# A change to a kernel

A Trainium2 kernel in raw Bass. Each change is traced through the code before it is run; then its result is given, and at the end why.

## The inputs

From the reference program:

~~~python
D_MODEL = 1024
BATCH = 1
SEQ = 512
DEPTH = 2
N_META = 16
NORM_EPS = 1e-6
SSM_D_INNER = 2 * D_MODEL
SSM_HEAD_DIM = 64
SSM_HEADS = SSM_D_INNER // SSM_HEAD_DIM
SSM_GROUPS = 4
SSM_HEADS_PER_GROUP = SSM_HEADS // SSM_GROUPS
SSM_STATE = 128
SSM_CONV = 4
SSM_CHUNK = 256
SSM_CONV_DIM = SSM_D_INNER + 2 * SSM_GROUPS * SSM_STATE
SSM_IN_DIM = SSM_D_INNER + SSM_CONV_DIM + SSM_HEADS
SB_HEAD_DIM = 64
SB_HEADS = D_MODEL // SB_HEAD_DIM
SB_WIDTH = SB_HEADS * SB_HEAD_DIM
SB_Q_BLOCK = 128
D_FF = 256 * ((8 * D_MODEL // 3 + 255) // 256)
FFN_CONV = 3
HEAD_DIM = 64
FOX_HEADS = 8
RET_HEADS = 8
FOX_WIDTH = FOX_HEADS * HEAD_DIM
RET_WIDTH = RET_HEADS * HEAD_DIM
EVEN_MIX_WIDTH = FOX_WIDTH + RET_WIDTH
FOX_Q_BLOCK = 128
RET_CHUNK = 128
EVEN_SIZES = (FOX_WIDTH, FOX_WIDTH, FOX_WIDTH, FOX_HEADS, RET_WIDTH, RET_WIDTH, RET_WIDTH, EVEN_MIX_WIDTH)
EVEN_IN = sum(EVEN_SIZES)
EVEN_SPLITS = tuple(int(v) for v in np.cumsum(EVEN_SIZES)[:-1])
NSA_HEADS = 16
def setup_inputs(seed=0):
    out = dict(first_inputs(seed))
    for name, value in second_inputs(seed + 1).items():
        if name != "x":
            out[name + "_2"] = value
    return out
def setup_inputs(seed=0):
    import zlib
    import numpy as np
    out = dict(_drawn_inputs(seed))
    spreads = {}
    factors = {'kv_norm': 4.857,
     'sb_norm': 8.0,
     'ffn_norm': 2.926,
     'ffn_conv_b': 2.876,
     'even_b_f_2': 42.352,
     'even_gn_g_2': 2.894,
     'odd_norm_g_2': 3.478,
     'odd_b_gate_2': 7.019,
     'odd_pe_k_2': 8.0,
     'odd_pe_v_2': 3.523}
    for name, (base, spread) in spreads.items():
        noise = np.random.default_rng([zlib.crc32(name.encode()), seed]).standard_normal(out[name].shape)
        drawn = base * np.exp(spread * noise) if base else spread * noise
        out[name] = jnp.asarray(drawn.astype(out[name].dtype))
    for name, factor in factors.items():
        out[name] = (out[name] * factor).astype(out[name].dtype)
    return out
~~~

## The kernel

This version passes the check below. Parts that the changes do not touch are left out, as marked.

~~~python
from contextlib import ExitStack
import numpy as np
import concourse.bass as bass
from concourse import mybir
F32 = mybir.dt.float32
ACT = mybir.ActivationFunctionType
ALU = mybir.AluOpType
AX = mybir.AxisListType
P = 128
D = 1024
KD = D // P
META = 16
S = 512
L = META + S
LH = L // 2
SKIP = META - 2
L1 = L - SKIP
BANK = 512
# ... lines 19 to 21 left out
GROUPS = 4
# ... lines 23 to 31 left out
FOXH = 8
RETH = 8
# ... lines 34 to 37 left out
R = 4
SLOT = 2048
PIECES = 4
DK = FT // 2
FIRST = 3
WEIGHT_GAIN = {"sbv": "kv_norm", "sbk": "kv_norm", "sbq": "sb_norm"}
# ... lines 44 to 63 left out
def ssd_order():
    def projections(g):
        return [("B", g, 0), ("C", g, 0)] + [("x", g, j) for j in range(4)]
    def through(g, tiles):
        out = [("carry", g, 0)]
        then = [("z", g + 1, 0), ("bt", g + 1, 0)] if g + 1 < GROUPS else []
# ... lines 70 to 88 left out
        last = g == GROUPS - 1
# ... lines 90 to 119 left out
STREAM = [("ssd", len(SSD_UNITS)), ("ffn0a", 11), ("down0a", 8), ("ffn0b", 11), ("down0b", 8),
# ... lines 121 to 123 left out
          ("ev_z", 4), ("eout", 4),
          ("od_q", 4), ("od_kc", 1), ("od_vc", 1), ("od_ks", 1), ("od_kw", 1), ("od_vs", 1),
          ("od_vw", 1), ("od_z", 4), ("ck", 2), ("cv", 2), ("oout", 4)]
TILES = [("ssd", len(SSD_M)), ("ffn0a", 22), ("down0a", 8), ("ffn0b", 22), ("down0b", 8),
# ... lines 128 to 134 stand in the diff
SBU = 3 * SBH // 2
SBW = 1360
TOP = 17.0
# ... lines 138 to 144 stand in the diff
ODD_TILES = [[(0, 3, 0)], [(0, 2, 0), (0, 0, 384)], [(1, 3, 0)], [(1, 2, 0), (1, 0, 384)], [(0, 1, 0), (1, 1, 256)]]
def bases(pairs):
# ... lines 147 to 154 left out
H0 = {}
# ... lines 156 to 169 left out
def build(nc, x_in, stream, down, params_in, tables_in, out):
    ctx = ExitStack()
    with ctx:
        def sb(name, shape):
            return ctx.enter_context(nc.sbuf_tensor(name, shape, F32))
# ... lines 175 to 182 left out
        def sem(name):
            if name not in sems:
                sems[name] = ctx.enter_context(nc.semaphore(name))
            return sems[name]
# ... lines 187 to 189 left out
        uT, uT_at = sb_at("uT", [P, KD, L])
        sq = sb("sq", [P, 2, L])
        sd = sb("sd", [P, L])
        rstd = sd
        ARENA = 30864
        HS = 2
# ... lines 196 to 201 left out
        PC = ctx.enter_context(nc.psum_tensor("PC", [P, 2, BANK], F32))
        PD = ctx.enter_context(nc.psum_tensor("PD", [P, 2, BANK], F32))
# ... lines 204 to 229 left out
        def r32(ap, first=None):
            for at, cols, t in rounded[ap.tensor.name]:
                if at == first or first is None and at <= ap.offset < at + cols:
                    return bass.AP(tensor=t, offset=ap.offset - at if at else ap.offset,
                                   ap=((cols, P),) + tuple(ap.ap)[1:])
# ... lines 235 to 237 left out
        uhs = uh[:, :, 0:S]
# ... lines 239 to 242 left out
        def raw_slot(n):
            return ring[:, n % HS, :]
        def rest_slot(n):
            return ring[:, HS + n % HS, :]
        def high_slot(n):
            return arena[:, HRING + n % HS * SLOT:HRING + (n % HS + 1) * SLOT]
# ... lines 249 to 258 left out
        ident, ones = prm("ident"), prm("ones")
# ... lines 260 to 274 left out
        raw_ready = [sem(f"raw_ready{r}") for r in range(HS)]
# ... lines 276 to 302 left out
        def signal(eng, *what):
            eng.drain()
            for s in what:
                eng.sem_inc(s, 1)
# ... lines 307 to 319 left out
        ssd = carve([("Xs", 2, 4, L), ("YH", 4, L), ("Zs", 4, L), ("Bs", L), ("Cs", 2, L), ("acs", L), ("pick", 32),
                     ("dtT", 5, 32), ("acsT", 5, 32), ("w2", 5, 32), ("dC", 5, 32),
                     ("Btok", 5, P), ("Gm", 4, P), ("Gm0", 16), ("S", 4, 512), ("Dm", 2, 512), ("L0", HPG, 16),
                     ("raw", CONV - 1 + L), ("cv", 2, L), ("ea", 1), ("xdt", 5, 512), ("xw2", 4, 512),
                     ("GA", L)])
# ... lines 325 to 329 left out
        sums = PC[:, :, :].rearrange("p a b -> p (a b)")[:, V0:V0 + L]
# ... lines 331 to 355 left out
        def sb_out(j):
            return PD[:, :, :].rearrange("p a b -> p (a b)")[:, 2 * BANK - L:2 * BANK]
        vT = arena[:, sbm["W"].offset:sbm["W"].offset + KD * L].rearrange("p (k l) -> p k l", k=KD)
# ... lines 359 to 365 stand in the diff
            kind, _, part = MIX[n]
            ret = kind == "ret"
            tiles = ([(0, 0)], [(1, 0), (3, 384)], [(2, 0)]) if ret else ([(3, 0)], [(2, 0), (0, 384)], [(1, 0)])
            return [(a, at, S - P * a if ret else P * (a + 1)) for a, at in tiles[part]]
        def mix_x_of(n):
            return ev["X"][:, sum(mix_before(n)) % 4, :, :]
        def mix_s(n, e):
            return PS[n % 2][:, e * BANK:(e + 1) * BANK]
        od = carve([("q", 8, S), ("z", 8, S), ("A2", 2, NG, 16, CB + 2), ("ksd", NG, S), ("kwd", NG, S), ("vs", 4, 256), ("vw", 4, 256),
                    ("gates", 48, 4), ("cmp_bias", NH, P), ("h1", 2, P), ("h1v", 2, NG, 4, CB), ("kcmp", P),
                    ("hb", 4), ("mxc", 16), ("rsc", 16), ("cfc", 16), ("cg", NH, 4), ("nm", 4, 4), ("rs", 4, 4),
                    ("gap", 60), ("Vbd", NG, 256), ("PT", 2, 2, S), ("PTc", S)])
# ... lines 378 to 400 left out
        uv = uT[:, :, 0:S]
# ... lines 402 to 414 left out
        def _(sp):
            def load_stage(stage, n, first_unit=0):
# ... lines 417 to 420 left out
                def load(it, r, first):
# ... lines 422 to 429 left out
                    else:
# ... lines 431 to 442 left out
                        elif n_ >= R:
                            sp.wait_ge(ps_full, used_up(U0[stage] + r - R))
# ... lines 445 to 447 left out
                if stage == "ssd":
                    load(0, 1, True)
                    sp.dma_start(par[:, PAR_A:], params_in[:, PAR_A:]).then_inc(sem("loaded_b"), 16)
# ... lines 451 to 465 left out
            sp.dma_start(par[:, 0:PAR_A], params_in[:, 0:PAR_A]).then_inc(loaded, 16)
            sp.dma_start(raw_slot(0), stream[0:1, :, :].rearrange("a p n -> (a p) n")).then_inc(raw_ready[0], 16)
            for k in range(0, KD, 2):
# ... lines 469 to 476 stand in the diff
                            sp.wait_ge(sem("rt_x"), 3 * t)
                        else:
# ... lines 479 to 484 stand in the diff
                    for which, (raw, moved) in enumerate((("kc", 1), ("vc", 1), ("ks", 0), ("kw", 0))):
                        sp.wait_ge(sem("odk_full"), 2 * which + 2)
                        for gg in range(NG):
                            src = odr[raw][DH * (gg % 2):DH * (gg % 2) + DH, gg // 2, :]
                            if moved:
                                dst = od["A2"][:, which, gg, :, :].rearrange("p j c -> p (j c)")
                                w = CB + 2
                                sp.dma_start(dst[0:DH, :], src).then_inc(sem("dup"), 16)
                                sp.dma_start(dst[DH:P, 0:15 * w], src[:, w:16 * w]).then_inc(sem("dup"), 16)
                                sp.dma_start(dst[DH:P, 15 * w:15 * w + CB], src[:, 1:1 + CB]).then_inc(sem("dup"), 16)
                            else:
                                dst = od["ksd" if raw == "ks" else "kwd"][:, gg, :]
                                sp.dma_start(dst[0:DH, :], src).then_inc(sem("dup"), 16)
                                sp.dma_start(dst[DH:P, :], src).then_inc(sem("dup"), 16)
                if stage == "od_z":
                    sp.wait_ge(sem("dup"), 16 * 10 * NG)
# ... lines 501 to 503 left out
            for k in range(0, KD, 2):
                sp.wait_ge(sem("out_full"), k + 2)
                sp.dma_start(out.rearrange("p (k l) -> p k l", k=KD)[:, k:k + 2, :], uv[:, k:k + 2, :]).then_inc(stored, 16)
            sp.wait_ge(stored, 16 * KD // 2)
        @block.tensor
        def _(pe):
# ... lines 510 to 534 left out
            def project(stage, it, per, j, r, k_n, mcol, moving, high=None, ready=None, within=None, tile=None):
                if tile is None:
                    tile = ssd_tile(j) if stage == "ssd" else tile_of(stage, j)
                width = moving.shape[2]
                v0 = first_column(width)
                cut = lambda w: w[:, 0:k_n * (DK * P if k_n == DK else SLOT) // k_n].rearrange("p (k m) -> p k m", k=k_n)
                w = cut(rest_slot(H0[stage] + r) if high is not None else ring[:, slot_of(stage, r), :])
                for k in range(k_n):
                    if within and k == k_n - 1:
                        within()
                    if ready:
                        pe.wait_ge(ready[0], (ready[1][k] if isinstance(ready[1], list) else ready[1] + k) + 1)
                    for a, b in pieces(width):
                        out_, first, last_ = tile[:, v0 + a:v0 + b], k == 0, k == k_n - 1
                        if high is None:
                            last = mm(out_, w[:, k, mcol:mcol + P], moving[:, k, a:b], start=first, stop=last_)
                        else:
                            wh = cut(high_slot(H0[stage] + r))
                            last = three(out_, w[:, k, mcol:mcol + P], wh[:, k, mcol:mcol + P], moving[:, k, a:b],
                                         high[:, k, a:b], first, last_)
                return last
            def unit_ready(stage, it, r):
                if stage in RUN_OF:
                    done, value = rest_done(H0[stage] + r)
                    pe.wait_ge(done, it * R + value)
                else:
                    pe.wait_ge(w_ready[slot_of(stage, r)], 16 * it + 16 * (nth_plain(stage, r) // R + 1))
            def project_units(stage, units, moving, high=None, ready=None, within=None):
                first = units[0] if isinstance(units, range) else 0
                for r in units if isinstance(units, range) else range(units):
                    unit_ready(stage, 0, r)
                    for m in range(2):
                        acquire(pe, stage, 0, 2 * R, 2 * r + m)
                        new = r == first and m == 0
                        project(stage, 0, 2 * R, 2 * r + m, r, KD, m * P, moving, high, ready if new else None,
                                within if new else None).then_inc(ps_full, 1)
# ... lines 571 to 775 left out
            def sb_sums(u):
                def add(e, a, w, rhs):
# ... lines 778 to 818 left out
            project_units("wo", 4, ol[:, :, SKIP:], oh[:, :, SKIP:], (sem("oT_full"), 0))
# ... lines 820 to 827 left out
            for x in "fr":
                project_units(f"ev_q{x}", 2, uv, uhs, (u_full, U_BASE["even"]) if x == "f" else None,
                              (lambda: stats("even", S, True)) if x == "f" else None)
                project_units(f"ev_k{x}", 2, uv, uhs)
# ... lines 832 to 855 stand in the diff
                    for e in range(2):
                        rows = slice(DH * e, DH * e + DH)
                        q, k = ev["q"][rows, tile, :], ev["k"][rows, tile, :]
                        st, mv = (k[:, a * P:(a + 1) * P], q[:, a * P:S]) if ret else (q[:, a * P:(a + 1) * P], k[:, 0:w])
                        last = mm(mix_s(n, e)[:, at:at + w], st, mv, start=m == 0, stop=True, skip_group_check=m > 0)
                if not ret:
                    for e in range(2):
                        for a, at, w in mix_parts(n):
                            last = mm(mix_s(n, e)[:, at + w - P:at + w], ident_b[:, :], hidden_b[:, :], start=False,
                                      stop=True, skip_group_check=True)
                last.then_inc(sem("mix_s"), 1)
# ... lines 867 to 876 left out
            def fox_outputs(n):
# ... lines 878 to 881 left out
                if part == 0 and t:
                    pe.wait_ge(sem("y_raw"), 2 * t - 1)
# ... lines 884 to 890 left out
                if part == 2:
                    last.then_inc(sem("fo_full"), 1)
            def ret_outputs(n):
                _, t, part = MIX[n]
                pe.wait_ge(sem("rt_x"), mix_before(n)[1] + 1)
                if part == 0 and t:
                    pe.wait_ge(sem("gl_full"), t)
                for i, at, w in mix_parts(n):
                    for e in range(2):
                        last = mm(PD[DH * e:DH * e + DH, 1, i * P:S], ev["vr"][:, i, (2 * t + e) * DH:(2 * t + e + 1) * DH],
                                  mix_x_of(n)[:, e, at:at + w], start=part == 0, stop=True, skip_group_check=True)
                if part == 2:
                    last.then_inc(sem("ro_full"), 1)
# ... lines 904 to 915 stand in the diff
                        ret_outputs(n)
                    elif MIX[n][0] == "fox":
                        fox_transposes(n)
                if n + 3 < len(MIX):
# ... lines 920 to 929 stand in the diff
            pe.wait_ge(sem("wf_full"), 2)
# ... lines 931 to 943 left out
            for which, stage in enumerate(("ck", "cv")):
                for hid in range(2):
# ... lines 946 to 949 left out
                    for l2 in range(16):
# ... lines 951 to 958 stand in the diff
                    last = mm(PC[:, 0, 0:P], prm("wk2").rearrange("p (a m) -> p a m", a=2)[:, hid, :], od["h1"][:, hid, :],
# ... lines 960 to 962 left out
                pe.wait_ge(sem("zs_full"), 15)
# ... lines 964 to 968 left out
            def odd_scores(n):
                kind, t, u = ODD[n]
# ... lines 971 to 1010 left out
            def odd_outputs(n):
# ... lines 1012 to 1014 left out
                if n == 0:
                    pe.wait_ge(sem("od_full"), 5)
                    pe.wait_ge(sem("zs_full"), 16)
# ... lines 1018 to 1021 left out
                for branch, a, at, w in odd_tiles(n):
                    for b in range(a + 1):
                        for e in range(2):
                            last = mm(PD[DH * e:DH * e + DH, t % 2, a * P:(a + 1) * P],
                                      od["vw" if branch else "vs"][:, b, g * DH:(g + 1) * DH],
                                      od["PT"][:, f % 2, e, at + b * P:at + (b + 1) * P],
                                      start=u == 0 and t % 2 == 0 and b == 0, stop=True,
# ... lines 1029 to 1043 stand in the diff
                if n < len(ODD):
                    odd_transposes(n)
# ... lines 1046 to 1051 left out
            project_units("oout", 4, yl, yh, (sem("y_full"), 8))
            stats("last", S)
        @block.scalar
        def _(act):
            A = nc.scalar.activation
            act.wait_ge(loaded, 16)
            def hand_over(name, h, k, high=None):
                width = h.shape[2]
                act.wait_ge(h_upd, H_BASE[name] + k + 1)
                if high is not None:
                    A(r32(high[:, k, 0:width]), h[:, k, :], ACT.Copy, scale=gain_of(name, k)).then_inc(sem("uh_full"), 1)
# ... lines 1063 to 1096 left out
            def high_part(stage, it, r):
# ... lines 1098 to 1103 left out
                act.wait_ge(raw_ready[h % HS], it * (R // HS) * 16 + 16 * (h // HS + 1))
                if real in WEIGHT_GAIN:
                    for k in range(KD):
                        cols = slice(256 * k, 256 * k + 256)
                        last = A(r32(high_slot(h)[:, cols]), raw_slot(h)[:, cols], ACT.Copy,
                                 scale=prm(WEIGHT_GAIN[real])[:, k:k + 1])
                    last.then_inc(sem("high_full"), 1)
                else:
                    A(r32(high_slot(h)[:, 0:width]), raw_slot(h)[:, 0:width], ACT.Copy).then_inc(sem("high_full"), 1)
            def high_first(stage):
                for r in range(HS):
                    high_part(stage, 0, r)
            def high_next(stage, it, r):
                high_part(stage, it, r + HS)
            def watch(stage, n_tiles, per_unit, each=None):
                for r in range(n_tiles // per_unit):
                    tile_wait(act, stage, 0, n_tiles, (r + 1) * per_unit - 1)
                    high_next(stage, 0, r)
                    if each:
# ... lines 1123 to 1125 left out
            for k in range(KD):
                if k % 2 == 0:
                    act.wait_ge(sem(f"x_in{k // 2}"), 16)
                A(r32(uh[:, k, :]), hT[:, k, :], ACT.Copy, scale=prm("ssd_norm")[:, k:k + 1]).then_inc(sem("uh0_full"), 1)
                if k >= 2:
                    act.wait_ge(sem("sum_seen"), k - 1)
                A(sq[:, k % 2, :], hT[:, k, :], ACT.Square).then_inc(sem("square_full"), 1)
# ... lines 1133 to 1287 left out
            def silu_z(stage, z, base, n=8):
                for j in range(n):
                    act.wait_ge(sem("zs_full"), base + j + 1)
# ... lines 1291 to 1306 stand in the diff
                        for m, (a, at, w) in enumerate(mix_parts(n)):
                            x = mix_x_of(n)[:, e, at:at + w]
                            c = 2 * e + m
                            A(x, x, ACT.Exp, bias=ev["nm"][:, f % 4, c:c + 1], scale=-1.0,
                              accum_out=ev["rs"][:, f % 4, c:c + 1])
                        signal(act, sem("fx_e"))
            def fox_copy(n):
# ... lines 1314 to 1316 left out
                A(ev["PT"][:, f % 2, 1, 0:used], PC[:, 1, 0:used], ACT.Copy).then_inc(sem("fx_c1"), 1)
# ... lines 1318 to 1343 stand in the diff
            act.wait_ge(sem("g_full"), 1)
# ... lines 1345 to 1351 left out
            for which, stage in enumerate(("ck", "cv")):
                for hid in range(2):
# ... lines 1354 to 1361 left out
                    else:
                        A(od["h1v"][:, hid, 0, :, :], t[:, 0:CB].unsqueeze(1).to_broadcast([P, 4, CB]), ACT.Silu, bias=b_)
                        for g in range(1, NG):
# ... lines 1365 to 1374 stand in the diff
            nc.scalar.preload_act_table_set("natural_log_exp_and_others")
            def odd_exp(n):
# ... lines 1377 to 1382 left out
                for e in range(2):
                    for m, (_, _, at, w) in enumerate(odd_tiles(n)):
# ... lines 1385 to 1397 stand in the diff
                    return
                act.wait_ge(sem("ns_t"), 2 * f + 2)
# ... lines 1400 to 1406 stand in the diff
            for i in range(4):
                rows = slice(CB * i, CB * (i + 1))
                A(od["Vbd"][rows, :, i * DH:(i + 1) * DH], PD[rows, 0, 0:256].rearrange("p (g d) -> p g d", g=NG), ACT.Copy)
# ... lines 1410 to 1412 left out
            for n in range(len(ODD) + 3):
# ... lines 1414 to 1417 left out
                if n >= 3 and ODD[n - 3][0] == "pair" and ODD[n - 3][2] == 4:
                    t = ODD[n - 3][1]
                    act.wait_ge(sem("ny_raw"), t + 1)
                    A(r32(yh[:, t, :], 0), sq[:, t % 2, 0:S], ACT.Copy).then_inc(sem("ny_high"), 1)
# ... lines 1422 to 1426 left out
        def _(dve):
# ... lines 1428 to 1476 left out
            def scaled(stage, n, dst, width, scale=None, done=None, each=None, then=None, at=0):
                v0 = first_column(width)
                for j in range(n):
                    tile_wait(dve, stage, 0, 2, j)
                    t = tile_of(stage, j)[:, v0:v0 + width]
                    if scale is None:
                        V.tensor_tensor(dst[:, j, 0:width], t, rstd[:, 0:width], ALU.mult).then_inc(free_of(stage, j), 1)
                    else:
                        V.scalar_tensor_tensor(dst[:, j, 0:width], t, scale, rstd[:, at:at + width], ALU.mult, ALU.mult
                                               ).then_inc(free_of(stage, j), 1)
                    if each:
                        signal(dve, each)
                    if then:
                        then(j)
                if done:
                    signal(dve, done)
# ... lines 1493 to 1687 left out
            def gained_rest(n):
                stage, r = gained[n]
                dve.wait_ge(sem("high_full"), H0[stage] + r + 1)
                rest, raw, top = (slot(H0[stage] + r) for slot in (rest_slot, raw_slot, high_slot))
                for k in range(KD):
                    cut = slice(256 * k, 256 * k + 256)
# ... lines 1694 to 1711 left out
            def ffn_dve(i):
# ... lines 1713 to 1735 left out
                def scale(r, m):
# ... lines 1737 to 1791 left out
            scaled("sbq", 8, sbm["qT"][:, :, SKIP:], L1, DH ** -0.5, sem("qkv_full"),
                   then=lambda j: gained_rest(10 + j // 2) if j in (1, 3) else None, at=SKIP)
# ... lines 1794 to 1796 left out
                    V.tensor_scalar(sbm["A"][:, e, sb_zone(u)], sb_z(u, e), TOP, None, ALU.min).then_inc(sem("z_top"), 1)
# ... lines 1798 to 1800 left out
                    V.tensor_tensor(sbm["SP"][:, e, sb_zone(u)], sb_z(u, e), sbm["A"][:, e, sb_zone(u)], ALU.max
                                    ).then_inc(sem("sp_full2"), 1)
# ... lines 1803 to 1838 left out
            V.tensor_tensor_scan(ev["negc"][0:FOXH, :], fone, fl, 0.0, ALU.mult, ALU.add)
            signal(dve, sem("negc_full"))
            evacuate_v("ev_vf", 2, ev["vf"], done=sem("ev_full"))
            scaled("ev_qr", 4, ev["q"][:, 4:8, :], S, done=sem("ev_full"))
            scaled("ev_kr", 4, ev["k"][:, 4:8, :], S, done=sem("ev_full"))
# ... lines 1844 to 1846 left out
            def centred(t):
# ... lines 1848 to 1851 left out
                V.scalar_tensor_tensor(v3, total.unsqueeze(2).to_broadcast([P, RETH, DH]), -1.0 / DH, v3,
                                       ALU.mult, ALU.add).then_inc(sem("ev_full"), 1)
            def residual_stream(k):
                if k < 4:
# ... lines 1856 to 1867 stand in the diff
                    if part == 0:
                        dve.wait_ge(sem("decay_in"), 16 * (t + 1))
                    for i, at, w in mix_parts(n):
                        last = V.tensor_tensor(mix_x_of(n)[:, :, at:at + w],
                                               PS[n % 2].rearrange("p (e c) -> p e c", e=2)[:, :, at:at + w],
                                               ev["decay"][:, :, 0:w], ALU.mult)
# ... lines 1874 to 1885 stand in the diff
                if n >= len(MIX) or MIX[n][0] != "fox":
                    return
                f = mix_before(n)[0]
                r = ev["rs"][:, f % 4, 0:4] if len(mix_parts(n)) == 2 else ev["rs"][:, f % 4, 0:4:2]
                dve.wait_ge(sem("fx_e"), 2 * f + 2)
                V.reciprocal(r, r).then_inc(sem("fx_r"), 1)
# ... lines 1892 to 1896 left out
            def mix_low(c, k):
# ... lines 1898 to 1929 stand in the diff
            for x in ("kc", "vc"):
                V.memset(by_offset(odr[x])[:, :, :, CB:CB + 2], 0.0)
            signal(dve, sem("pad2"))
            scaled("od_q", 8, od["q"], S, DH ** -0.5, sem("od_full"))
# ... lines 1934 to 1952 left out
            def positions():
                dve.wait_ge(sem("dup"), 16 * 10 * NG)
                for which, pe_ in enumerate(("pe_k", "pe_v")):
                    for o in range(2):
                        last = V.tensor_copy(od["A2"][:, which, :, 0:16:2, CB + o],
                                             prm(pe_)[:, 8 * o:8 * o + 8].unsqueeze(1).to_broadcast([P, NG, 8]))
# ... lines 1959 to 1968 stand in the diff
                if n >= 4:
# ... lines 1970 to 2005 left out
            def odd_invert(n):
                if n >= len(ODD) or ODD[n][0] != "pair":
                    return
                f, _ = odd_before(n)
# ... lines 2010 to 2021 stand in the diff
            odd_x(2)
            dve.wait_ge(sem("z_full2"), 2)
            for n in range(len(ODD) + 4):
# ... lines 2025 to 2036 left out
                if n >= 2 and n - 2 < len(ODD) and ODD[n - 2][0] == "pair" and ODD[n - 2][2] == 4:
                    t = ODD[n - 2][1]
                    dve.wait_ge(sem("no_full"), t + 1)
                    V.tensor_tensor(sq[:, t % 2, 0:S], PD[:, t % 2, :], od["z"][:, t, :], ALU.mult).then_inc(sem("ny_raw"), 1)
# ... lines 2041 to 2051 left out
        def _(pool):
            G = nc.gpsimd
            pool.wait_ge(loaded, 16)
            def rest(h, width):
                low, raw, high = (slot(h) for slot in (rest_slot, raw_slot, high_slot))
                for a in range(0, width, width // PIECES):
                    cut = slice(a, a + width // PIECES)
                    last = G.tensor_tensor(r32(low[:, cut]), raw[:, cut], split(high[:, cut]), ALU.subtract)
                last.then_inc(sem("rest_full"), 1)
            def piece(h, n):
                low, raw, high = (slot(h) for slot in (rest_slot, raw_slot, high_slot))
                if n == 0:
                    pool.wait_ge(sem("high_full"), h + 1)
                cut = slice(SLOT // PIECES * n, SLOT // PIECES * (n + 1))
                last = G.tensor_tensor(r32(low[:, cut]), raw[:, cut], split(high[:, cut]), ALU.subtract)
                if n == PIECES - 1:
                    last.then_inc(sem("rest_full"), 1)
            def rests(first, last, skip=0, units=None):
                names = [stage for stage, _ in STREAM if stage in RUN_OF]
                for stage in names[names.index(first):names.index(last) + 1]:
                    if stage in WEIGHT_GAIN:
                        continue
                    width, n = width_of(stage), dict(STREAM)[stage]
                    a = skip if stage == first else 0
                    b = units if units and stage == last else n
                    def body(it, count):
                        for r in range(count):
                            pool.wait_ge(sem("high_full"), it * R + H0[stage] + r + 1)
                            rest(H0[stage] + r, width)
                    if (a, b) == (0, n):
                        steps(pool, n, R, body)
                    else:
                        for r in range(a, b):
                            pool.wait_ge(sem("high_full"), H0[stage] + r + 1)
                            rest(H0[stage] + r, width)
# ... lines 2087 to 2121 left out
            def sb_later(j, e, zone):
                sp_, u_ = sbm["SP"][:, e, :], sbm["U"][:, e, :]
                pool.wait_ge(sem("sp_full2"), 6 * j + 2 * zone + e + 1)
                if zone == 0:
# ... lines 2126 to 2131 left out
                    G.tensor_tensor(u_[:, 272:416], sp_[:, 128:272], u_[:, 0:144], ALU.add).then_inc(sem("later"), 1)
                else:
                    G.tensor_copy(u_[:, 416:544], sp_[:, 432:560])
                    pool.wait_ge(sem("later"), 4 * j + e + 1)
                    G.tensor_tensor(u_[:, 544:816], sp_[:, 560:832], u_[:, 144:416], ALU.add).then_inc(sem("later"), 1)
            for j in range(SBH // 2):
# ... lines 2138 to 2144 stand in the diff
                    for e in range(2):
                        if e == 0:
                            pool.wait_ge(sem("fx_r"), f + 1)
                        for m, (a, at, w) in enumerate(mix_parts(n)):
# ... lines 2149 to 2154 stand in the diff
                            prm("cmp_seen").rearrange("p (a c) -> p a c", a=4)[:, :, 0].unsqueeze(1).to_broadcast([P, NH, 4]),
                            ALU.mult)
# ... lines 2157 to 2163 left out
            for n, (kind, t, u) in enumerate(ODD):
# ... lines 2165 to 2176 left out
                for e in range(2):
                    for m, (b, a, at, w) in enumerate(odd_tiles(n)):
                        x, i = od_x[:, n % 4, e, at:at + w], 2 * e + m
                        last = G.tensor_scalar(x, x, od["rs"][:, n % 4, i:i + 1],
# ... lines 2181 to 2187 stand in the diff
                if 16 <= f < 16 + HS * PIECES:
                    piece(H0["oout"] + (f - 16) // PIECES, (f - 16) % PIECES)
            rests("oout", "oout", skip=HS)
# ... lines 2191 to 2195 left out
def pack(i):
# ... lines 2197 to 2199 left out
    units = []
# ... lines 2201 to 2216 left out
    ev = i["even_w_in_2"][0]
# ... lines 2218 to 2220 left out
    od = i["odd_w_in_2"][0]
# ... lines 2222 to 2306 left out
~~~

## The check

Each version is built for the chip and then run in the instruction-level simulator with its race detector on. The run must end, and the outputs must be finite and agree with the reference within bounds. A version can fail by a data race, a semaphore race, a deadlock, NaN or inf, wrong values, a read of memory that it has not written, or a refusal by the build. The simulator fills memory that was never written with NaN and refuses most reads of bytes that still belong to an earlier tile.

## Change 1, to the kernel above

~~~diff
--- before.py
+++ after.py
@@ -128,7 +128,7 @@
          ("sbv", 8), ("sbk", 8), ("vt", 5), ("sbq", 8), ("wo", 8),
          ("ffn1a", 22), ("down1a", 8), ("ffn1b", 22), ("down1b", 8),
          ("ev_qf", 4), ("ev_kf", 4), ("ev_f", 1), ("ev_vf", 8), ("ev_qr", 4), ("ev_kr", 4), ("ev_vr", 8),
-         ("ev_z", 8), ("eout", 8),
+         ("ev_z", 6), ("eout", 8),
          ("od_q", 8), ("od_g", 1), ("od_kc", 2), ("od_vc", 2), ("od_ks", 2), ("od_kw", 2),
          ("od_vs", 4), ("od_vw", 4), ("od_z", 6), ("ck", 2), ("cv", 2), ("oout", 8)]
 SPLIT_RUNS = [("ssd", "od_z"), ("oout", "oout")]
@@ -138,7 +138,7 @@
 CW = CB + 1
 A2W = 16 * CB + 32
 MIX = [(kind, t, part) for t in range(RETH // 2)
-       for kind, part in (("sums", 0), ("fox", 0), ("ret", 0), ("fox", 1), ("ret", 1), ("ret", 2), ("fox", 2))]
+       for kind, part in (("fox", 0), ("ret", 0), ("fox", 1), ("ret", 1), ("ret", 2), ("fox", 2))]
 ODD = [part for t in range(NH // 2)
        for part in [("pair", t, 0), ("pair", t, 1)] + ([("blocks", t // 2, 0)] if t % 2 == 0 else []) +
        [("pair", t, u) for u in range(2, 5)]]
@@ -359,7 +359,9 @@
         ev = carve([("q", 8, S), ("k", 8, S), ("vf", 4, S), ("vr", 4, S), ("z", 8, S), ("negc", S),
                     ("decay", 2, S), ("go", S), ("gd", S), ("mean", P), ("nm", 4, 4), ("rs", 4, 4), ("X", 4, 2, S),
                     ("PT", 2, 2, S)])
-        mix_sums = uT[:, :, :].rearrange("p k l -> p (k l)")[:, 0:4 * S].rearrange("p (n e c) -> p n e c", n=2, e=2)
+        mix_sums = uT[:, :, :].rearrange("p k l -> p (k l)")[:, 0:8 * S].rearrange("p (h c) -> p h c", h=8)
+        def mix_sums_of(h):
+            return (ev["go"], ev["gd"])[h] if h < 2 else mix_sums[:, h, :]
         def mix_before(n):
             return tuple(sum(kind == of for kind, _, _ in MIX[:n]) for of in ("fox", "ret"))
         def mix_parts(n):
@@ -469,8 +471,16 @@
                 sp.dma_start(hT[:, k:k + 2, :].rearrange("p k l -> p (k l)"), x_in[:, k * L:(k + 2) * L]
                              ).then_inc(sem(f"x_in{k // 2}"), 16)
             for stage, n in STREAM:
-                load_stage(stage, n, 1 if stage in ("ssd", "od_z") else 0)
+                load_stage(stage, 2 if stage == "eout" else n, 1 if stage in ("ssd", "od_z") else 0)
                 if stage in ("ev_z", "eout"):
+                    for h in range(0, 2) if stage == "ev_z" else range(2, FOXH):
+                        if h == 0:
+                            sp.wait_ge(sem("negc_full"), 1)
+                        elif h == 2:
+                            sp.wait_ge(sem("late_z"), 2)
+                        row = ev["negc"][h:h + 1, :]
+                        sp.dma_start(mix_sums_of(h), row.unsqueeze(1).to_broadcast([1, P, S])
+                                     ).then_inc(sem("negc_in"), 16)
                     for t in range(0, 1) if stage == "ev_z" else range(1, 4):
                         at = TABLES["decay"][0] + 2 * S * t
                         if t:
@@ -479,6 +489,8 @@
                             sp.wait_ge(h_upd, H_BASE["even"] + KD)
                         sp.dma_start(ev["decay"].rearrange("p a b -> p (a b)"), tables_in[:, at:at + 2 * S]
                                      ).then_inc(sem("decay_in"), 16)
+                if stage == "eout":
+                    load_stage("eout", 4, 2)
                 if stage == "od_vw":
                     load_stage("od_z", 1)
                     sp.wait_ge(sem("pad2"), 1)
@@ -832,24 +844,20 @@
                 if x == "f":
                     forget("ev_f")
                 tokens_major(f"ev_v{x}", 2, uv, uhs, S)
-            project_units("ev_z", 4, uv, uhs)
+            project_units("ev_z", 3, uv, uhs)
+            def late_gate(stage, m):
+                if m == 0:
+                    unit_ready(stage, 0, 3)
+                project(stage, 0, 2 * R, 6 + m, 3, KD, m * P, uv, uhs, tile=PD[:, m, :]).then_inc(sem("late_z"), 1)
             def mix_scores(n):
                 kind, t, part = MIX[n]
                 if n >= 2:
                     other, t_ = MIX[n - 2][0:2]
                     fox, ret = mix_before(n - 2)
-                    if other == "sums":
-                        pe.wait_ge(sem("nb_full"), 2 * t_ + 2)
-                    elif other == "fox":
+                    if other == "fox":
                         pe.wait_ge(sem("fx_x"), fox + 1)
                     else:
                         pe.wait_ge(sem("rt_x"), ret + 1)
-                if kind == "sums":
-                    for e in range(2):
-                        h = 2 * t + e
-                        mm(mix_s(n, e), ident[0:FOXH, h:h + 1].to_broadcast([FOXH, P]), ev["negc"][0:FOXH, :],
-                           start=True, stop=True).then_inc(sem("nb_ps"), 1)
-                    return
                 ret = kind == "ret"
                 tile = 4 + t if ret else t
                 for m, (a, at, w) in enumerate(mix_parts(n)):
@@ -904,12 +912,15 @@
             def group_mean(t):
                 pe.wait_ge(sem("go_full"), t + 1)
                 mm(PD[:, 1, :], ev["mean"], ev["go"], start=True, stop=True).then_inc(sem("gm_full"), 1)
+            late_gate("ev_z", 0)
             pe.wait_ge(sem("ev_full"), 9)
-            pe.wait_ge(sem("negc_full"), 1)
             for n in range(2):
                 acquire(pe, "eout", 0, 2, n)
-            for n in range(3):
+            for n in range(2):
                 mix_scores(n)
+            late_gate("ev_z", 1)
+            mix_scores(2)
+            pe.wait_ge(sem("zs_full"), 8)
             for n in range(len(MIX) + 1):
                 if n < len(MIX):
                     if MIX[n][0] == "ret":
@@ -920,10 +931,8 @@
                     mix_scores(n + 3)
                 if n and MIX[n - 1][0] == "fox":
                     fox_outputs(n - 1)
-                if n == len(MIX) - 1:
-                    group_mean(n // 7)
-                if n and n % 7 == 0 and n < len(MIX):
-                    group_mean(n // 7 - 1)
+                if n % 6 == 5:
+                    group_mean(n // 6)
             project_units("eout", 4, yl, yh, (sem("y_full"), [2 * k if k < 4 else 2 * k - 7 for k in range(KD)]))
             project_units("od_q", 4, uv, uhs, (u_full, U_BASE["odd"]), lambda: stats("odd", S, True))
             acquire(pe, "od_g", 0, 2, 0)
@@ -951,8 +960,6 @@
                         last = mm(t[:, 0:NG * CW].rearrange("p (g c) -> p g c", g=NG), w[:, l2, :],
                                   od["A2"][:, which, :, 2 * l2 % 16, l2 // 8:l2 // 8 + CW], start=l2 == 0, stop=l2 == 15)
                     last.then_inc(ps_full, 1)
-            def late_gate(m):
-                project("od_z", 0, 2 * R, 6 + m, 3, KD, m * P, uv, uhs, tile=PD[:, m, :]).then_inc(sem("late_z"), 1)
             def compressed():
                 pe.wait_ge(sem("h1_full"), 2)
                 for hid in range(2):
@@ -1029,15 +1036,14 @@
                                       skip_group_check=True)
                 if u == 4:
                     last.then_inc(sem("no_full"), 1)
-            unit_ready("od_z", 0, 3)
-            late_gate(0)
+            late_gate("od_z", 0)
             for n in range(2):
                 acquire(pe, "oout", 0, 2, n)
             pe.wait_ge(sem("od_full"), 3)
             for n in range(2):
                 odd_scores(n)
             compressed()
-            late_gate(1)
+            late_gate("od_z", 1)
             pe.wait_ge(sem("od_full"), 4)
             odd_scores(2)
             for n in range(len(ODD) + 1):
@@ -1291,16 +1297,21 @@
                     A(z[:, j, :], z[:, j, :], ACT.Silu)
                     if j % 2:
                         high_next(stage, 0, j // 2)
-            silu_z("ev_z", ev["z"], 0)
-            signal(act, sem("z_full2"))
+            def late_silu(z, base, j):
+                act.wait_ge(sem("zs_full"), base + j + 1)
+                A(z[:, j, :], z[:, j, :], ACT.Silu)
+            def high_piece(h, n):
+                if n == 0:
+                    act.wait_ge(raw_ready[h % HS], 16 * (h // HS + 1))
+                cut = slice(SLOT // PIECES * n, SLOT // PIECES * (n + 1))
+                last = A(r32(high_slot(h)[:, cut]), raw_slot(h)[:, cut], ACT.Copy)
+                if n == PIECES - 1:
+                    last.then_inc(sem("high_full"), 1)
+            silu_z("ev_z", ev["z"], 0, 6)
+            late_silu(ev["z"], 0, 6)
             nc.scalar.preload_act_table_set("natural_log_exp_and_others")
             def mix_ahead(n):
-                kind, t, part = MIX[n]
-                if kind == "sums":
-                    for e in range(2):
-                        act.wait_ge(sem("nb_ps"), 2 * t + e + 1)
-                        A(mix_sums[:, t % 2, e, :], mix_s(n, e), ACT.Copy).then_inc(sem("nb_full"), 1)
-                if kind == "fox":
+                if MIX[n][0] == "fox":
                     f = mix_before(n)[0]
                     act.wait_ge(sem("fx_x"), f + 1)
                     for e in range(2):
@@ -1318,26 +1329,31 @@
             def mix_high(c, k):
                 act.wait_ge(sem("y_raw"), c + 1)
                 A(r32(yh[:, k, :], 0), sq[:, c % 2, 0:S], ACT.Copy).then_inc(sem("y_high"), 1)
-            for n in range(3):
-                mix_ahead(n)
+            mix_ahead(0)
+            late_silu(ev["z"], 0, 7)
+            signal(act, sem("z_full2"))
+            nc.scalar.preload_act_table_set("natural_log_exp_and_others")
+            mix_ahead(2)
             for n in range(len(MIX) + 4):
-                t = n // 7
+                t = n // 6
                 if n < len(MIX) and MIX[n][0] == "fox":
                     fox_copy(n)
                 if n + 3 < len(MIX):
                     mix_ahead(n + 3)
-                if n % 7 == 6:
+                if n % 6 == 4 and n < len(MIX):
                     act.wait_ge(sem("gd_full"), t + 1)
                     A(ev["go"], ev["gd"], ACT.Square).then_inc(sem("go_full"), 1)
-                if n and n % 7 == 0:
-                    act.wait_ge(sem("gm_full"), t)
+                if n % 6 == 5:
+                    act.wait_ge(sem("gm_full"), t + 1)
                     A(ev["go"], PD[:, 1, :], ACT.Ln, bias=prm("gn_eps")).then_inc(sem("gl_full"), 1)
-                    act.wait_ge(sem("gl_full"), t)
+                    act.wait_ge(sem("gl_full"), t + 1)
                     A(ev["go"], ev["go"], ACT.Exp, scale=-0.5).then_inc(sem("gr_full"), 1)
-                if n >= 7 and n % 7 == 2:
+                if n >= 6 and n % 6 == 1:
                     mix_high(2 * t - 2, t - 1)
-                if n >= 7 and n % 7 == 3:
+                if n >= 6 and n % 6 == 2:
                     mix_high(2 * t - 1, 3 + t)
+                if 6 <= n < 6 + PIECES:
+                    high_piece(H0["eout"] + 1, n - 6)
             watch("eout", 8, 2, lambda k: hand_over("odd", h2, k, uhs))
             deviation("odd", S, True)
             watch("od_q", 8, 2)
@@ -1365,10 +1381,7 @@
                             A(od["h1v"][:, hid, g, :, :], t[:, CW * g:CW * g + CB].unsqueeze(1).to_broadcast([P, 4, CB]),
                               ACT.Silu, bias=b_)
                     signal(act, free_of(stage, hid), sem("h1_full"))
-            def late_silu(j):
-                act.wait_ge(sem("zs_full"), 8 + j + 1)
-                A(od["z"][:, j, :], od["z"][:, j, :], ACT.Silu)
-            late_silu(6)
+            late_silu(od["z"], 8, 6)
             act.wait_ge(sem("cmp_out"), 1)
             A(od["kcmp"], PC[:, 0, 0:P], ACT.Copy)
             signal(act, sem("od_full"))
@@ -1385,13 +1398,6 @@
                         x, i = od_x[:, n % 4, e, at:at + w], 2 * e + m
                         A(x, x, ACT.Exp, bias=od["nm"][:, n % 4, i:i + 1], scale=-1.0, accum_out=od["rs"][:, n % 4, i:i + 1])
                     signal(act, sem("ns_e"))
-            def high_piece(h, n):
-                if n == 0:
-                    act.wait_ge(raw_ready[h % HS], 16 * (h // HS + 1))
-                cut = slice(SLOT // PIECES * n, SLOT // PIECES * (n + 1))
-                last = A(r32(high_slot(h)[:, cut]), raw_slot(h)[:, cut], ACT.Copy)
-                if n == PIECES - 1:
-                    last.then_inc(sem("high_full"), 1)
             def odd_copy(n):
                 f, c = odd_before(n)
                 if ODD[n][0] == "blocks":
@@ -1400,7 +1406,7 @@
                 A(od["PT"][:, f % 2, 1, :], PC[:, 1, :], ACT.Copy).then_inc(sem("ns_c1"), 1)
             for n in range(2):
                 odd_exp(n)
-            late_silu(7)
+            late_silu(od["z"], 8, 7)
             signal(act, sem("z_full2"))
             act.wait_ge(sem("cmp_out"), 2)
             act.wait_ge(sem("vbd_zero"), 1)
@@ -1856,12 +1862,13 @@
                     centred(k)
                 V.scalar_tensor_tensor(h2[:, k, :], h2[:, k, :], prm("final_norm")[:, k:k + 1], sq[:, 1, 0:S],
                                        ALU.mult, ALU.mult)
-            scaled("ev_z", 8, ev["z"], S, each=sem("zs_full"), then=residual_stream)
-            dve.drain()
+            scaled("ev_z", 6, ev["z"], S, each=sem("zs_full"), then=residual_stream)
+            def late_z(z, of, m):
+                dve.wait_ge(sem("late_z"), of + m + 1)
+                V.tensor_tensor(z[:, 6 + m, :], PD[:, m, :], rstd[:, 0:S], ALU.mult)
+                signal(dve, sem("zs_full"))
             def mix_x(n):
                 kind, t, part = MIX[n]
-                if kind == "sums":
-                    return
                 f, r = mix_before(n)
                 dve.wait_ge(sem("mix_s"), f + r + 1)
                 if kind == "ret":
@@ -1874,12 +1881,12 @@
                     last.then_inc(sem("rt_x"), 1)
                     return
                 if part == 0:
-                    dve.wait_ge(sem("nb_full"), 2 * t + 2)
+                    dve.wait_ge(sem("negc_in"), 32 * (t + 1))
                 for e in range(2):
                     for m, (a, at, w) in enumerate(mix_parts(n)):
                         c = 2 * e + m
                         V.tensor_tensor_reduce(out=mix_x_of(n)[:, e, at:at + w], in0=mix_s(n, e)[:, at:at + w],
-                                               in1=mix_sums[:, t % 2, e, 0:w], scale=-1.0, scalar=3e38, op0=ALU.add,
+                                               in1=mix_sums_of(2 * t + e)[:, 0:w], scale=-1.0, scalar=3e38, op0=ALU.add,
                                                op1=ALU.min, accum_out=ev["nm"][:, f % 4, c:c + 1])
                 signal(dve, sem("fx_x"))
             def mix_invert(n):
@@ -1898,32 +1905,38 @@
                 dve.wait_ge(sem("y_high"), c + 1)
                 V.tensor_tensor(r32(yl[:, k, :], 0), sq[:, c % 2, 0:S], split(yh[:, k, :], 0), ALU.subtract
                                 ).then_inc(sem("y_full"), 1)
-            for n in range(3):
+            late_z(ev["z"], 0, 0)
+            residual_stream(6)
+            for n in range(2):
                 mix_x(n)
-            mix_invert(1)
-            dve.wait_ge(sem("z_full2"), 1)
-            for n in range(len(MIX) + 5):
-                t = n // 7
+            mix_invert(0)
+            late_z(ev["z"], 0, 1)
+            mix_x(2)
+            residual_stream(7)
+            dve.drain()
+            for n in range(len(MIX) + 4):
+                t = n // 6
                 if n < len(MIX) and MIX[n][0] == "fox":
                     fox_copy(n)
+                if n % 6 == 4 and n < len(MIX):
+                    dve.wait_ge(sem("ro_full"), t + 1)
+                    V.tensor_copy(ev["gd"], PD[:, 1, :]).then_inc(sem("gd_full"), 1)
+                if n >= 6 and n % 6 == 1:
+                    dve.wait_ge(sem("z_full2"), 1)
+                    dve.wait_ge(sem("fo_full"), t)
+                    V.tensor_tensor(sq[:, 0, 0:S], PD[:, 0, :], ev["z"][:, t - 1, :], ALU.mult).then_inc(sem("y_raw"), 1)
                 if n + 3 < len(MIX):
                     mix_x(n + 3)
                 mix_invert(n + 2)
-                if n % 7 == 5 and t < RETH // 2:
-                    dve.wait_ge(sem("ro_full"), t + 1)
-                    V.tensor_copy(ev["gd"], PD[:, 1, :]).then_inc(sem("gd_full"), 1)
-                if n >= 7 and n % 7 == 1:
-                    dve.wait_ge(sem("fo_full"), t)
-                    V.tensor_tensor(sq[:, 0, 0:S], PD[:, 0, :], ev["z"][:, t - 1, :], ALU.mult).then_inc(sem("y_raw"), 1)
-                if n >= 7 and n % 7 == 2:
+                if n >= 6 and n % 6 == 1:
                     dve.wait_ge(sem("gr_full"), t)
                     y = sq[:, 1, 0:S]
                     V.scalar_tensor_tensor(y, ev["gd"], prm("gn_g")[:, t - 1:t], ev["z"][:, 3 + t, :], ALU.mult, ALU.mult)
                     dve.drain()
                     V.tensor_tensor(y, y, ev["go"], ALU.mult).then_inc(sem("y_raw"), 1)
-                if n >= 7 and n % 7 == 3:
+                if n >= 6 and n % 6 == 2:
                     mix_low(2 * t - 2, t - 1)
-                if n >= 7 and n % 7 == 4:
+                if n >= 6 and n % 6 == 3:
                     mix_low(2 * t - 1, 3 + t)
             residual("eout", "odd", h2, uv, uhs)
             inverse("odd", S, True)
@@ -1959,10 +1972,6 @@
                 last.then_inc(sem("pe_in"), 1)
             scaled("od_z", 6, od["z"], S, each=sem("zs_full"),
                    then=lambda j: positions() if j == 4 else None)
-            def late_z(m):
-                dve.wait_ge(sem("late_z"), m + 1)
-                V.tensor_tensor(od["z"][:, 6 + m, :], PD[:, m, :], rstd[:, 0:S], ALU.mult)
-                signal(dve, sem("zs_full"))
             def odd_x(n):
                 kind, t, u = ODD[n]
                 dve.wait_ge(sem("ns_s"), n + 1)
@@ -2010,12 +2019,12 @@
                 r = od["rs"][:, n % 4, 0:4] if len(odd_tiles(n)) == 2 else od["rs"][:, n % 4, 0:4:2]
                 dve.wait_ge(sem("ns_e"), 2 * f + 2)
                 V.reciprocal(r, r).then_inc(sem("ns_r"), 1)
-            late_z(0)
+            late_z(od["z"], 2, 0)
             for n in range(2):
                 odd_x(n)
             for n in range(2):
                 odd_invert(n)
-            late_z(1)
+            late_z(od["z"], 2, 1)
             V.memset(od["Vbd"][:, :, :], 0.0)
             signal(dve, sem("vbd_zero"))
             dve.wait_ge(sem("loaded_b"), 32)
@@ -2138,7 +2147,7 @@
                 for zone in range(2):
                     for e in range(2):
                         sb_later(j, e, zone)
-            rests("wo", "eout", skip=HS, units=HS)
+            rests("wo", "eout", skip=HS, units=1)
             for n in range(len(MIX)):
                 if MIX[n][0] == "fox":
                     f = mix_before(n)[0]
@@ -2149,6 +2158,8 @@
                             x, c = mix_x_of(n)[:, e, at:at + w], 2 * e + m
                             last = G.tensor_scalar(x, x, ev["rs"][:, f % 4, c:c + 1], prm("ones")[:, 0:1], ALU.mult, ALU.mult)
                         last.then_inc(sem("fx_p"), 1)
+                if 10 <= n < 10 + PIECES:
+                    piece(H0["eout"] + 1, n - 10)
             rests("eout", "od_z", skip=HS)
             pool.wait_ge(sem("gates_full"), 1)
             G.tensor_tensor(od["cg"], od["gates"].rearrange("p (h b) a -> p h b a", b=3)[:, :, 0, :],
@@ -2181,7 +2192,7 @@
                                                od["gates"][:, 6 * t + 3 * e + 1 + b, a:a + 1], ALU.mult, ALU.mult)
                     last.then_inc(sem(f"ns_p{e}"), 1)
                 if (t, u) == (0, 1):
-                    pool.wait_ge(sem("late_z"), 2)
+                    pool.wait_ge(sem("late_z"), 4)
                     odd_tables(1)
                 if u == 0 and 1 <= t < NH // 2 - 1:
                     odd_tables(t + 1)
~~~

### Trace

1. Hunks in order.
   - TILES: `ev_z` goes from 8 to 6 tiles.
   - MIX: "sums" goes, leaving 6 entries per t and 24 in all.
   - `mix_sums` becomes 8 rows of S in uT, and heads 0 and 1 use `ev["go"]` and `ev["gd"]`.
   - SP: eout loads are split 2 + 2, with eight broadcast DMAs of `negc` rows on `negc_in` between them.
   - PE: `late_gate` for ev_z into PD banks 0 and 1. The `nb_ps` matmuls go and group_mean moves to n % 6 == 5.
   - ACT: `late_silu` and `high_piece` move up, and eout unit 1's high part is done in pieces at n = 6..9.
   - DVE: `late_z`, the `negc_in` wait, and new loop phases.
   - Pool: eout units=1, pieces at n = 10..13, and late_z wait 4.

2. uT bounds. uT holds KD*L = 8*528 = 4224 words per partition and `0:8*S` is 4096, so it fits. uv, the moving operand of late_gate, overlaps those words. The h >= 2 rows wait `sp.wait_ge(sem("late_z"), 2)`, and late_z reaches 2 only on completion of late_gate m=1, the last uv read before the mix. Overwriting uT is ordered.

3. go and gd as landing rows. Head 0 waits `negc_full` 1, which follows the scan. `mix_x(5)`, the last fox part of t=0, runs at DVE n=2. DVE writes gd at n=4, and ACT squares into go after `gd_full` 1. Both overwrites follow the reads.

4. Startup order, looking for a cycle. PE: late_gate 0, scores 0 and 1, late_gate 1, scores 2 (waits fx_x 1). DVE: late_z 0, mix_x 0 and 1, mix_invert 0 (fx_e 2), late_z 1, mix_x 2. ACT: silu 0..6, mix_ahead(0) (fx_x 1, gives fx_e 2), silu 7. SP sends heads 0 and 1 before asking for late_z 2, and decay t=0 follows them ahead of the eout loads. No cycle.

5. Weights. ACT's silu_z with 6 tiles gives high parts of ev_z units 2 and 3 and eout unit 0. Unit 3 is ready for late_gate without help from the mix. Eout unit 1 gets its high pieces at ACT n = 6..9, and Pool waits `high_full` for it at n=10. `rests(..., units=1)` covers eout unit 0 and `rests("eout", ..., skip=HS)` resumes at 2, so each unit is served once. SP loads eout 2 and 3 after the decay tables. Those tables need only rt_x 3, 6, 9, reached by mix work that does not use eout 2 and 3. The counts agree.

6. PD reuse. late_gate writes banks 0 and 1, and `pe.wait_ge(sem("zs_full"), 8)` stands before the output loop, after both DVE reads. Earlier PD users in the left-out lines cannot be judged.

7. Group norm at t=0. ro_full 1 comes from ret_outputs(4). DVE n=4 copies to gd, ACT n=4 squares, PE n=5 takes the mean, and ACT n=5 waits gm_full 1 and writes go. DVE n=7 reads gd and go, and the next gd write is n=10. The last t has its mean at n=23, gated products at DVE n=25, ACT mix_high at 25 and 26, and mix_low at 26 and 27. The ranges of 28 reach all of them.

8. fox output. fox_outputs(6) asks `y_raw` 1 at PE n=7. DVE gives it at n=7, now before mix_x(10), after fo_full 1 from PE n=6. The scores PE needs before that wait for mix_x 7, done at DVE n=4. It closes.

9. Shared counts of `late_z` and `zs_full`. ev_z brings late_z to 2 and zs_full to 8. od_z uses offset `of`=2 and base 8, and Pool's 4 means both od_z gates. These match.

10. The `negc_in` semaphore. Does `dve.wait_ge(sem("negc_in"), 32 * (t + 1))` name particular DMAs? SP issues h=0,1 in the ev_z pass, then h=2..7 in one run: the only wait in that run is at `elif h == 2`, with nothing between h=3 and h=4. The total is 8*16 = 128. At t=1 DVE waits for 64, meaning heads 0..3, while heads 4..7 may be in flight and can add another 64.

11. Could queue order save that? One queue does not give completion order. The Trainium skill's page on DMA says up to 16 engines post their +1 separately and that two in-flight DMAs sharing a semaphore let a later one's early completions fill an earlier one's count. So 64 can be met with head 3 incomplete and parts of head 4 counted. The same holds for t=2 (96) against heads 6 and 7. Only t=3 (128) is the full total.

12. Is t=0 also exposed? PE's scores 0 and 1 and late_gate 1 do not wait for DVE's mix_x(0), so late_z can reach 2 and head 2 can be issued while head 0 or 1 is still landing. The wait for 32 can then be met by head 2's increments. SP never waits on negc_in before head 2.

13. Among the other DMA semaphores here, `x_in{k // 2}` and `raw_ready[r]` are separate per transfer or slot. `dup` is waited for at its full 16*10*NG. `decay_in` is waited for in steps of 16, but each later load first waits `rt_x` 3*t, hence after DVE used the former table. `negc_in` has no such link.

14. Removed waits: `nb_full` had held mix_x until ACT copied both heads, and `nb_ps` paired with it. Their replacement is only the negc_in wait, so a loose count leaves the head rows in uT without an ordered producer for `in1=mix_sums_of(2 * t + e)`.

15. Weighing. Steps 2 to 9 show no certain deadlock or layout error. The fault is step 10's: intermediate thresholds on one semaphore that several unordered DMAs raise. The unordered read of head rows follows from it as a data race, but the wait itself is ambiguous first. The forecast is a semaphore race on `negc_in`, at the wait for 32 or at the latest 64.

Verdict before the run: it fails with a semaphore race (chance of passing: 14 in 100).

### Result

The version failed with a semaphore race.

~~~text
SemaphoreRace: SP (I-394) increments semaphore 126:negc_in from 32 to 48 and is not ordered after DVE (I-22276)'s wait for it >= 32, which can be met by SP (I-385) (incremented it to 16), SP (I-386) (incremented it to 32) and also by SP (I-386) (incremented it to 32) and this update: on hardware the wait may pass after either.
~~~

## Trying a fix

Steps 10 and 12 found this fault. I-385 and I-386 are the DMAs of heads 0 and 1, I-394 is likely head 2's, and I-22276 is DVE's t=0 wait for 32. The waits for 64 and 96 repeat the slip among heads 2 to 7.

~~~diff
--- before.py
+++ after.py
@@ -479,4 +479,5 @@
                         elif h == 2:
                             sp.wait_ge(sem("late_z"), 2)
+                            sp.wait_ge(sem("negc_in"), 32)
                         row = ev["negc"][h:h + 1, :]
                         sp.dma_start(mix_sums_of(h), row.unsqueeze(1).to_broadcast([1, P, S])
@@ -1882,5 +1883,5 @@
                     return
                 if part == 0:
-                    dve.wait_ge(sem("negc_in"), 32 * (t + 1))
+                    dve.wait_ge(sem("negc_in"), 16 * FOXH if t else 32)
                 for e in range(2):
                     for m, (a, at, w) in enumerate(mix_parts(n)):
~~~

Head 2 now starts only after heads 0 and 1 have given their 32, so no later increment can meet DVE's first wait. From t=1 on DVE waits for 128, the total of eight heads. SP waits only on transfers already issued, and heads 2 to 7 need late_z 2 but no later mix step, so no cycle appears. No semaphore is added. A second fault in the shifted phases or left-out lines remains possible. Chance of passing: 80 in 100.

The patched version passed the check.

The run confirms that the patched counts and waits pass the check; the patched version was not run on a chip. The patch cures the fault but adds order: head 2 cannot overlap the landing of heads 0 and 1, and at t=1 DVE also waits for heads 4 to 7, whose rows it reads at t=2 and t=3. No run tested either edited line alone. I-394 is head 2's DMA: the message has it raise the count from 32 to 48, each DMA on `negc_in` adds 16, and head 2's is the third that SP issues.

## Why change 1 failed

A wait for a count names particular DMAs only if every increment that it does not count is ordered after the wait, or after all the increments that it does count. The gate `late_z` gave neither order. The detector applies this rule, and the Trainium skill's DMA page gives its ground. That page reports stale data on trn2 from such sharing, so a chip could read unlanded rows too. Before the change ACT alone raised `nb_full`, in program order, so each total stood for particular copies.

The trace in hindsight. The forecast was right. Step 12 decided it: it names the wait for 32 and head 2's increments. Steps 10 and 11 describe the same flaw at 64 and 96, which this run did not report.

Step 1 is false in placing eight `negc` DMAs between the two halves of the eout loads: heads 0 and 1 are issued in the ev_z pass, so only six stand there, as step 10 has it.

Step 8 is false in "wait for mix_x 7, done at DVE n=4". At PE n=7 the preceding call is `mix_scores(10)`, which waits for `MIX[8]`, so `mix_x(8)`, done at DVE n=5. That still precedes DVE n=7, so its conclusion stands.

Step 5's unit assignment rests partly on left-out lines of `high_part`. Step 6 says that earlier PD users are not printed. The patched version, which keeps the rest of the change, passed.

To carry over. When several DMAs share one semaphore and a consumer waits for an intermediate total, check that each later DMA is issued only after the consumer's wait, or after a wait for the full count of the earlier DMAs; a gate fed by another engine's work gives that order only if that work is itself ordered after one of those waits, as `rt_x` is for the `decay_in` loads and `late_z` was not for `negc_in`.
